# A change to a kernel

A Trainium2 kernel in raw Bass. Each change is traced through the code before it is run; then its result is given, and at the end why.

## The inputs

From the reference program:

~~~python
D_MODEL = 1024
BATCH = 1
SEQ = 512
DEPTH = 2
N_A = DEPTH // 2
N_B = DEPTH - N_A
POOL_WINDOWS = (2, 4, 8, 16)
POOL_GROUP = D_MODEL // len(POOL_WINDOWS)
N_HEADS = 16
HEAD_DIM = 64
N_KV_GROUPS = 4
HEADS_PER_GROUP = N_HEADS // N_KV_GROUPS
CMP_STRIDE = 16
CMP_LEN = 2 * CMP_STRIDE
CMP_HIDDEN = 128
SLC_BLOCK = 64
N_SELECT = 16
WINDOW = 512
Q_BLOCK = 64
N_BRANCH = 3
ROPE_THETA = 500000.0
ROT_DIM = HEAD_DIM // 4
D_FF = 2816
CONV_W = 3
PLE_DIM = 256
EPS = 1e-6
NEG = -1e30
FORCE_SCORE = 1e4
N_Q_HEADS = 8
N_KV_HEADS = 2
GROUP = N_Q_HEADS // N_KV_HEADS
WINDOW_2 = 128
ATTN_BLOCK = WINDOW_2
Q_WIDTH = N_Q_HEADS * HEAD_DIM
KV_WIDTH = N_KV_HEADS * HEAD_DIM
NUM_BUCKETS = 32
MAX_DISTANCE = 128
CONV_CHANNELS = D_MODEL // 2
CONV_WIDTH = 31
EVEN_IN = Q_WIDTH + 2 * KV_WIDTH + 2 * CONV_CHANNELS
EVEN_CAT = Q_WIDTH + CONV_CHANNELS
LRU_WIDTH = D_MODEL
LRU_HEADS = 8
LRU_BLOCK = LRU_WIDTH // LRU_HEADS
LRU_CONV_WIDTH = 4
RG_LRU_C = 8.0
RMS_EPS = 1e-6
LN_EPS = 1e-5
def setup_inputs(seed=0):
    out = dict(first_inputs(seed))
    for name, value in second_inputs(seed + 1).items():
        if name != "x":
            out[name + "_2"] = value
    return out
def setup_inputs(seed=0):
    import zlib
    import numpy as np
    out = dict(_drawn_inputs(seed))
    spreads = {}
    factors = {'norm_kv': 4.431,
     'cmp_pos_k': 8.0,
     'ffn_conv_b': 2.669,
     'norm_ple': 5.079,
     'norm_ffn1_2': 4.685,
     'norm_mix_2': 3.375,
     'norm_ffn2_2': 5.568,
     'attn_sinks_2': 27.675,
     'conv_ln_g_2': 22.066,
     'conv_ln_b_2': 22.727,
     'gate_a_b_2': 47.764,
     'gate_x_b_2': 31.503,
     'norm_final_2': 22.041,
     'conv_b_b_2': 8.0,
     'lru_conv_b_2': 4.387,
     'rel_bias_2': 3.17}
    for name, (base, spread) in spreads.items():
        noise = np.random.default_rng([zlib.crc32(name.encode()), seed]).standard_normal(out[name].shape)
        drawn = base * np.exp(spread * noise) if base else spread * noise
        out[name] = jnp.asarray(drawn.astype(out[name].dtype))
    for name, factor in factors.items():
        out[name] = (out[name] * factor).astype(out[name].dtype)
    return out
~~~

## The kernel

This version passes the check below. Parts that the changes do not touch are left out, as marked.

~~~python
from contextlib import ExitStack
import concourse.bass as bass
import numpy as np
from concourse import mybir
F32 = mybir.dt.float32
F32R = mybir.dt.float32r
BF16 = mybir.dt.bfloat16
I32 = mybir.dt.int32
ALU = mybir.AluOpType
ACT = mybir.ActivationFunctionType
AX = mybir.AxisListType.X
P = 128
T = 512
NT = T // P
D = 1024
ND = D // P
DFF = 2816
NF = DFF // P
HALF_F = NF // 2
SLOT = 16
# ... lines 21 to 24 left out
QK_SCALE = HD ** -0.5
# ... lines 26 to 31 left out
TAPS = 31
PAD = 3
CC = 4
BLOCK_F = 383
MAGIC = 12582912.0
TWO_PI = float(2 * np.pi)
PI32 = 3.1415925
C1 = 6.28125
C2 = float(np.float32(np.floor((TWO_PI - C1) * 2 ** 20) / 2 ** 20))
C3 = float(np.float32(TWO_PI - C1 - C2))
# ... lines 42 to 73 left out
PREPS = ["up0", "ple0", "kv", "up1", "ple1", "final1", "up2", "mixe", "up3", "up4", "mixo", "up5", "final2"]
GAIN = {"up0": "ffn0", "ple0": "ple0", "kv": "kv", "up1": "ffn1", "ple1": "ple1", "up2": "ffn2", "mixe": "mixe",
        "up3": "ffn3", "up4": "ffn4", "mixo": "mixo", "up5": "ffn5"}
PREP_OF = {n: i for i, n in enumerate(PREPS)}
H_COUNT = {}
_at = 0
for _name in PREPS:
    H_COUNT[_name] = _at
# ... lines 82 to 89 left out
STAGE_ORDER = []
# ... lines 91 to 97 left out
NEXT_PREP = {"pool": "up0", "down0": "ple0", "ple0": "kv", "wout0": "up1", "down1": "ple1", "ple1": "final1",
             "final1": "up2", "down2": "mixe", "wout1": "up3", "down3": "up4", "down4": "mixo", "wout2": "up5",
             "down5": "final2"}
BAND = P + CS
# ... lines 102 to 104 left out
ROPE_FREE = [FREE0["kproj"] + 5 + _r for _r in range(4)] + [None] + [FREE0["qproj"] + 1 + _r for _r in range(8)]
# ... lines 106 to 109 left out
T_ORDER = (0, 2, 3, 1)
USES = ((0,), (1,), (2, 3))
SLOTS = 4
CS_BANKS = (2, 3, 4, 7)
FLIP_BANKS = (1, 2, 7, 3)
ACC_BANKS = {1: 5, 2: 6}
Q_BANKS = (0, 1, 6)
# ... lines 117 to 123 stand in the diff
for _t in range(TAPS - 1 - FIRST_TAPS):
    TAP_STEPS += [(1, FIRST_TAPS + _t), (2, _t)]
TAP_STEPS += [(2, _t) for _t in range(TAPS - 1 - FIRST_TAPS, TAPS - 1)]
TAP_STEPS += [(CC - 1, _t) for _t in range(PE_TAPS, TAPS)]
TAP_PLACE = {_s: _i for _i, _s in enumerate(TAP_STEPS)}
IN_BANK = sum(EIN_TAPS.values()) + 6
MOVED_AT = {_c: 1 + max(_i for _i, _s in enumerate(TAP_STEPS[:IN_BANK]) if _s[0] == _c) for _c in (1, 2)}
# ... lines 131 to 140 left out
def pairs(eng, n, body, peel=0):
    if n > 2:
        for i in range(peel):
            body(i)
        with eng.Fori(peel, n - 1) as i:
            body(i)
        body(n - 1)
    else:
        for i in range(n):
            body(i)
def build(nc, a, stop_after=None):
    with ExitStack() as ctx:
        def sb(name, shape, dt=F32, to=ctx):
            return to.enter_context(nc.sbuf_tensor(name, shape, dt))
        def sem(name):
            return ctx.enter_context(nc.semaphore(name))
# ... lines 157 to 161 left out
        with ExitStack() as part:
            eprobs = [sb(f"eprobs{i}", [P, NT, 2 * P], to=part) for i in range(3)]
            eturned = [sb(f"eturned{i}", [P, 7 * P], to=part) for i in range(3)]
        h_hi = sb("h_hi", [P, ND, T], F32R)
# ... lines 166 to 170 left out
        rs = sb("rs", [P, T])
# ... lines 172 to 175 left out
        sq = sb("sq", [P, T])
        silu_g = sb("silu_g", [P, T])
# ... lines 178 to 180 left out
        eps = sb("eps", [P, 2])
# ... lines 182 to 199 left out
        with ExitStack() as part:
# ... lines 201 to 228 left out
            with ExitStack() as sub:
                rcos = sb("rcos", [P, T], to=sub)
                rsin = sb("rsin", [P, T], to=sub)
            o_f = [sb(f"o_f{i}", [P, T], to=part) for i in range(2)]
        with ExitStack() as part:
            beyond_act = sb("beyond_act", [P, 2 * NF * T], to=part)
            g_hi = sb("g_hi", [P, EARLY, T], F32R, to=part)
            g_lo = sb("g_lo", [P, EARLY, T], F32R, to=part)
            rs_one = sb("rs_one", [P, T], to=part)
            eps_ones = sb("eps_ones", [P, P], to=part)
            eps_two = sb("eps_two", [P, 1], to=part)
            gain_two = sb("gain_two", [P, ND], to=part)
        with ExitStack() as part:
            e_hi = sb("e_hi", [P, ND, T], F32R, to=part)
            with ExitStack() as sub:
                ebias = sb("ebias", [P, 8, 2 * P], to=sub)
                relb = sb("relb", [32, 8], to=sub)
                onehot = sb("onehot", [32, BLOCK_F + 1], to=sub)
                outside = sb("outside", [8, BLOCK_F + 1], to=sub)
                diag = sb("diag", [8, BLOCK_F + 1], to=sub)
                flip = sb("flip", [P, P], to=sub)
# ... lines 250 to 254 left out
            glu = sb("glu", [P, CC, TAPS - 1 + T], to=part)
            cy = sb("cy", [P, CC, T], to=part)
# ... lines 257 to 272 left out
        bank = [ctx.enter_context(nc.psum_tensor(f"bank{i}", [P, T], F32)) for i in range(8)]
        STAT, CONV_A, CONV_G, MISC, LN = 4, 5, 6, 7, 7
# ... lines 275 to 284 left out
        h_hi_done, h_lo_done = sem("h_hi_done"), sem("h_lo_done")
        sq_done, sq_added = sem("sq_done"), sem("sq_added")
        stat_done, root_done, rs_done = sem("stat_done"), sem("root_done"), sem("rs_done")
        seeded, tapped, silu_done, hid_done = sem("seeded"), sem("tapped"), sem("silu_done"), sem("hid_done")
        act_hi_done, act_lo_done = sem("act_hi_done"), sem("act_lo_done")
# ... lines 290 to 298 left out
        h2_hi_done, h2_lo_done = sem("h2_hi_done"), sem("h2_lo_done")
# ... lines 300 to 314 left out
        qk_done, max_done, nmax_done, exp_done = sem("qk_done"), sem("max_done"), sem("nmax_done"), sem("exp_done")
        fac_done, turned = sem("fac_done"), sem("turned")
        kept_a, pv_done = sem("kept_a"), sem("pv_done")
        o_hi_done, o_lo_done = sem("o_hi_done"), sem("o_lo_done")
        e_loaded, diag_mm, diag_vec, diag_out, diag_in, flipped, bias_kept = (
# ... lines 320 to 326 stand in the diff
        ln_mm, ln_vec, ln_sq, ln_act, ln_hi, ln_lo = (
            sem(n) for n in ("ln_mm", "ln_vec", "ln_sq", "ln_act", "ln_hi", "ln_lo"))
# ... lines 329 to 333 left out
        gel_done, y_done, y_hi, y_lo, e_norm, glu_zero = (sem(n) for n in ("gel_done", "y_done", "y_hi", "y_lo", "e_norm", "glu_zero"))
        out_ready, stored = sem("out_ready"), sem("stored")
        fold_set, sq_sum_two = sem("fold_set"), hid[:, 1]
        def input_of(n, k):
            return (g_hi[:, k], g_lo[:, k]) if n == 2 and k < EARLY else (h_hi[:, k], h_lo[:, k])
# ... lines 339 to 344 stand in the diff
            return vec[:, at:at + 1] if isinstance(at, int) else vec[:, bass.ds(at, 1)]
        enabled = STAGE_ORDER if stop_after is None else STAGE_ORDER[:STAGE_ORDER.index(stop_after) + 1]
        n_jobs = max([J0[s] + JOBS_OF[s] for s in enabled if s in J0])
# ... lines 348 to 351 left out
        def _(sp):
# ... lines 353 to 381 left out
            def load_all(stage):
                n = JOBS_OF[stage]
                if n < 8 or stage == "ple0":
                    for q in range(n):
                        load(stage, q, q)
                        if (stage, q) == ("kproj", 1):
# ... lines 388 to 394 stand in the diff
            for stage in enabled:
                if stage == "pool":
# ... lines 397 to 402 left out
                if stage in ("down0", "down1"):
                    l = int(stage[-1])
                    sp.wait_ge(hid_done, NF * (l + 1))
# ... lines 406 to 429 left out
        def _(pe):
# ... lines 431 to 458 left out
            def stats_of_both(stage):
                pe.wait_ge(fold_set, 2)
                pe.wait_ge(sq_added, 9 * (PREP_OF[stage] + 1))
# ... lines 462 to 464 left out
            def up(n):
                stage = f"up{n}"
                def body(i):
                    for u in range(2):
                        f, slot = 2 * i + u, (J0[stage] + u) % 2
                        pe.wait_ge(w_lo_done, J0[stage] + f + 1)
                        for g in range(2):
                            pe.wait_ge(acc_free, FREE0[stage] + 2 * f + g - 3)
                            for k in range(ND):
                                if u == 0 and g == 0:
                                    pe.wait_ge(h_lo_done, H_COUNT[stage] + k + 1)
# ... lines 476 to 482 stand in the diff
                stage, nxt = f"down{n}", NEXT_PREP[f"down{n}"]
                pe.wait_ge(acc_free, FREE0[stage] - 2)
                def body(i):
                    for u in range(4):
                        m, half, slot = 2 * i + u // 2, u % 2, (J0[stage] + u) % 2
# ... lines 488 to 500 stand in the diff
                def body(i):
                    for u in range(2):
# ... lines 503 to 505 left out
                        for k in range(ND):
                            if u == 0:
                                pe.wait_ge(h_lo_done, H_COUNT[stage] + k + 1)
                            mm = three(bank[2 * u][:], *tile_of(slot, k), h_hi[:, k], h_lo[:, k], k == 0, k == ND - 1)
                        mm.then_inc(seg_done, 1)
                        if isinstance(i, int) and m == 0:
# ... lines 512 to 660 left out
            def attention():
# ... lines 662 to 669 left out
                def qk(u, i):
                    s, b, g = unit(u)
                    t = T_ORDER[i]
                    n, cols = (t + 1) * P, slice(t * P, (t + 1) * P)
                    if u == 0 and i == 0:
                        pe.wait_ge(k_done, 8)
                        pe.wait_ge(k_hi_done, 16)
                        pe.wait_ge(k_lo_done, 8)
                        pe.wait_ge(acc_free, FREE0["qproj"] + 8)
                    if b == 0 and i == 0 and s < 12:
                        pe.wait_ge(q_lo_done, s + 1)
                    if b == 0 and i == 0 and s >= 12:
                        pe.wait_ge(cos_mul, 13 + s - 11)
                    if u >= 1:
                        pe.wait_ge(u_exp, 4 * (u - 1) + i + 1)
                    elif i == 1:
                        pe.wait_ge(cs_vec, CS_SHIFTED)
                    out = bank[t][:, 0:n]
                    pe.matmul(out, oq[:, s, cols], kst[:, b, g, 0, 0:n], start=True, stop=False)
                    pe.matmul(out, oq[:, s, cols], kst[:, b, g, 1, 0:n], start=False, stop=False)
                    pe.matmul(bank[t][:, cols], mask_bf[:, 0], mask_bf[:, 1], start=False, stop=True).then_inc(u_qk, 1)
                def turn(u, x):
                    n = 3 * u + x
                    if x == 0:
                        pe.wait_ge(u_scaled, NT * (u + 1))
                    if n >= 2:
                        pe.wait_ge(u_lo, n - 1)
                    else:
                        pe.wait_ge(cs_lo, n + 1)
                    for kb in USES[x]:
                        for t in range(kb, NT):
                            at, to = t * (t + 1) // 2 * P + kb * P, use_at(x, kb) + (t - kb) * P
                            mm = pe.transpose(bank[4 + n % 2][:, to:to + P], probs[u % 3][:, at:at + P], ident[:])
                    mm.then_inc(u_turned, 1)
                def pv(u, x):
                    s, b, g = unit(u)
                    n, out = 3 * u + x, bank[6 + s % 2]
                    if b == 0 and x == 0 and s >= 2:
                        pe.wait_ge(o_sum, s - 1)
                    if n == 0:
                        pe.wait_ge(acc_free, FREE0["vproj"] + NT)
                        pe.wait_ge(cs_lo, NT)
                    pe.wait_ge(u_lo, n + 1)
                    for kb in USES[x]:
                        at = n % SLOTS * T + use_at(x, kb)
                        wide = slice(at, at + (NT - kb) * P)
                        pe.matmul(out[:, kb * P:T], vst[:, kb, b, g], p_hi_ring[:, wide], start=b == 0 and kb == 0, stop=False)
                        mm = pe.matmul(out[:, kb * P:T], vst[:, kb, b, g], p_lo_ring[:, wide], start=False, stop=False)
                    mm.then_inc(u_pv, 1)
# ... lines 719 to 725 left out
                for u in range(UNITS + 4):
                    now, back, last = u < UNITS, 2 <= u < UNITS + 2, 3 <= u < UNITS + 3
# ... lines 728 to 751 left out
            def even():
# ... lines 753 to 780 left out
                def qk(u, t):
                    r, half = u // 2, u % 2
                    lo, n = (0, P) if t == 0 else ((t - 1) * P, 2 * P)
                    cols = slice(2 * P - n, 2 * P)
                    if u == 0 and t == 0:
# ... lines 786 to 794 stand in the diff
                def turn(u, x):
                    if x == 0:
                        pe.wait_ge(e_norm, 4 * (u + 1))
                    if u >= 1:
                        pe.wait_ge(kept_a, 2 * (u - 1) + x + 1)
                    elif x == 0:
                        pe.wait_ge(v_kept, 2)
                    else:
                        pe.wait_ge(y_tap, MOVED_AT[1])
                    for kb in (2 * x, 2 * x + 1):
                        for t in range(kb, min(kb + 2, NT)):
                            to, at = (kb % 2 * 2 + t - kb) * P, P if t == kb else 0
                            mm = pe.transpose(bank[4 + x][:, to:to + P], eprobs[u % 3][:, t, at:at + P], ident[:])
                    mm.then_inc(turned, 1)
                def pv(u, x):
                    r, half = u // 2, u % 2
                    if half == 0 and x == 0:
                        if r:
                            pe.wait_ge(o_lo_done, ND + r)
                        else:
                            pe.wait_ge(y_tap, MOVED_AT[2])
                    pe.wait_ge(kept_a, 2 * u + x + 1)
                    for kb in (2 * x, 2 * x + 1):
                        n, at = min(2, NT - kb) * P, x * 4 * P + kb % 2 * 2 * P
                        mm = pe.matmul(bank[6][:, kb * P:kb * P + n], vz[:, half, kb], eturned[u % 3][:, at:at + n],
                                       start=half == 0 and kb == 0, stop=half == 1 and kb == NT - 1, skip_group_check=True)
                    mm.then_inc(pv_done, 1)
                def taps(first, last):
                    for tap in range(first, min(last, PE_TAPS)):
                        if tap == 0:
                            pe.wait_ge(taps_made, 1)
                            pe.wait_ge(glu_zero, 1)
                            pe.wait_ge(glu_done, CC)
                        mm = pe.matmul(bank[MISC][:], tap_diag[:, tap], glu[:, CC - 1, tap:tap + T], start=tap == 0,
                                       stop=tap == PE_TAPS - 1)
                        if tap == PE_TAPS - 1:
                            mm.then_inc(y_made, 1)
                def layer_sums(i):
                    if i == 0:
                        pe.wait_ge(y_tap_first, TAPS - 1)
                        pe.wait_ge(y_tap, len(TAP_STEPS))
                    else:
                        pe.wait_ge(ln_vec, CC)
                    for c in range(CC):
                        if i:
                            pe.wait_ge(ln_sq, c + 1)
                        mm = pe.matmul(bank[LN][:], ones[:], (cy[:, c], squares_of[c])[i], start=c == 0, stop=c == CC - 1)
                    mm.then_inc(ln_mm, 1)
                made = 0
# ... lines 844 to 870 stand in the diff
                stage = "wout1"
                j = J0[stage]
                pe.wait_ge(w_lo_done, j + 1)
                for part, chunks in enumerate((range(CC, ND), range(CC))):
                    for n in range(2):
                        for k in chunks:
                            if n == 0:
                                if part == 0:
                                    pe.wait_ge(ln_lo, k - CC + 1)
# ... lines 880 to 887 left out
            def odd():
                def lru_gates(c):
                    if c == 0:
                        pe.wait_ge(w_lo_done, J0["lgate"] + 2)
                        pe.wait_ge(root_done, PREP_OF["mixo"] + 1)
# ... lines 893 to 954 left out
        def _(act):
# ... lines 956 to 1196 left out
            def attention():
# ... lines 1198 to 1235 left out
                for u in range(UNITS + 6):
                    now, back = u < UNITS, 2 <= u < UNITS + 2
# ... lines 1238 to 1266 left out
            def even():
                def first_products(start, end):
# ... lines 1269 to 1278 stand in the diff
                    if c == 0:
                        root("mixe")
# ... lines 1281 to 1283 left out
                    if 1 <= c < 4:
                        act.wait_ge(glu_done, c)
                        to = cy[:, 0] if c == 1 else bank[ACC_BANKS[c - 1]][:]
                        act.activation(to, glu[:, c - 1, TAPS - 1:], ACT.Identity, bias=col("cb_b", c - 1),
                                       scale=col("cb_w", (TAPS - 1) * CC + c - 1)).then_inc(y_seed, 1)
                    if c >= 1:
                        first_products(6 * (c - 1), 6 * c)
                act.activation(ident_r[:], ident[:], ACT.Copy).then_inc(ident_kept, 1)
                for i in range(4):
                    act.wait_ge(flipped, i + 1)
                    act.activation(eb_hi[:, 2 * i:2 * i + 2].rearrange("p h s -> p (h s)"), bank[FLIP_BANKS[i]][:], ACT.Copy,
                                   scale=1.0 / QK_SCALE).then_inc(bias_hi, 1)
# ... lines 1296 to 1298 left out
                for half in range(2):
                    cols = slice(half * HD, (half + 1) * HD)
                    act.activation(vz[:, half, :, cols], bank[4][:].rearrange("p (t q) -> p t q", t=NT)[:, :, cols], ACT.Copy)\
                        .then_inc(v_kept, 1)
# ... lines 1303 to 1313 stand in the diff
                    act.wait_ge(turned, 2 * u + x + 1)
                    if u >= 3:
                        act.wait_ge(pv_done, 2 * (u - 3) + x + 1)
                    at, n = x * 4 * P, E_SPANS[x]
                    act.activation(eturned[u % 3][:, at:at + n], bank[4 + x][:, 0:n], ACT.Copy).then_inc(kept_a, 1)
# ... lines 1319 to 1354 stand in the diff
            def odd():
                def split_gate_weights(g):
                    j = J0["lgate"] + g
                    act.wait_ge(w_loaded[j % 2], 16 * (j // 2 + 1))
                    act.activation(lg_hi[g][:], w_raw[j % 2][:, 0:ND * P], ACT.Copy).then_inc(w_hi_done, 1)
                def seed(c):
                    act.wait_ge(acc_free, FREE0["rec"] + c + 1)
                    act.activation(rc[:, c], taps_in[:, c % 2, PAD:], ACT.Identity, bias=col("lru_b", c),
                                   scale=col("lru_w", 3 * ND + c)).then_inc(r_seed, 1)
                def hi_of_rec(c):
                    act.wait_ge(r_tap, 3 * c + 3)
                    act.activation(r_hi[:, c], rc[:, c], ACT.Copy).then_inc(rc_hi, 1)
                def gates_of(c):
                    for g, (to, bias) in enumerate(((ra, "ga_b"), (ri, "gx_b"))):
                        act.wait_ge(lgate_done, 2 * c + g + 1)
                        act.activation(to[:, c], bank[4 + (2 * c + g) % 4][:], ACT.Sigmoid, bias=col(bias, c)).then_inc(g_sig, 1)
# ... lines 1371 to 1471 left out
        def _(dve):
# ... lines 1473 to 1597 left out
            def down(n):
# ... lines 1599 to 1601 left out
                def body(i):
# ... lines 1603 to 1633 left out
            def ple(l):
# ... lines 1635 to 1649 left out
                for m in range(ND):
                    u = m % 2
                    dve.wait_ge(seg_done, s0 + 2 * m + 1)
                    dve.tensor_tensor(ple_t[:, u], bank[2 * u][:], rs[:], ALU.mult).then_inc(acc_free, 1)
# ... lines 1654 to 1657 left out
                    add_to_x(nxt, m, ple_t[:, u], 1.0)
                    if 1 <= m < ND - 1:
# ... lines 1660 to 1667 stand in the diff
                    for m in range(EARLY, ND):
                        lo_of_two(m)
            def key_lo(m):
                dve.wait_ge(h2_hi_done, m + 1)
# ... lines 1672 to 1699 stand in the diff
                    dve.wait_ge(trig_step, 11)
                    dve.tensor_scalar(ang[3][:], ang[3][:], PI32, -PI32, ALU.min, ALU.max).then_inc(trig_step, 1)
            def rope_start(r, acc):
                if r >= 2:
                    dve.wait_ge(roped, r - 1)
                if r < 5:
                    dve.tensor_tensor(hid[:, r % 2], acc, rs[:], ALU.mult).then_inc(acc_free, 1)
                else:
                    dve.scalar_tensor_tensor(out=hid[:, r % 2], in0=acc, scalar=QK_SCALE, in1=rs[:], op0=ALU.mult,
# ... lines 1709 to 1933 left out
            def even():
                tapped_now = 0
                def conv_taps(count, end=2 * (TAPS - 1)):
                    nonlocal tapped_now
                    count = min(count, end - tapped_now)
                    for i in range(tapped_now, tapped_now + count):
                        c, tap = TAP_STEPS[i]
                        if (c, tap - 1) in TAP_PLACE:
                            dve.wait_ge(y_tap, TAP_PLACE[c, tap - 1] + 1)
                        else:
                            dve.wait_ge(glu_zero, 1)
                            dve.wait_ge(glu_done, c + 1)
                            dve.wait_ge(y_seed, c + 1)
                        held = c in ACC_BANKS and i < MOVED_AT[c]
                        acc = bank[ACC_BANKS[c]][:] if held else cy[:, c]
                        out = acc if held and i < MOVED_AT[c] - 1 else cy[:, c]
                        dve.scalar_tensor_tensor(out=out, in0=glu[:, c, tap:tap + T], scalar=col("cb_w", tap * CC + c),
                                                 in1=acc, op0=ALU.mult, op1=ALU.add).then_inc(y_tap, 1)
                    tapped_now += count
                dve.memset(glu[:, :, 0:TAPS - 1], 0.0).then_inc(glu_zero, 1)
                for q in range(6):
# ... lines 1955 to 1966 left out
                    if q == 4:
                        dve.wait_ge(e_loaded, 16 * 5)
                        dve.wait_ge(diag_mm, 1)
                        dve.tensor_tensor(diag[:], bank[MISC][0:8, 0:BLOCK_F + 1], outside[:], ALU.add).then_inc(diag_vec, 1)
# ... lines 1971 to 1975 left out
                for half in range(2):
                    rows = slice(half * HD, (half + 1) * HD)
                    dve.tensor_tensor(kz[rows, half], bank[0][rows], rs[rows], ALU.mult).then_inc(k_kept, 1)
# ... lines 1979 to 1986 left out
                conv_taps(6)
                dve.wait_ge(seg_done, SEG0["einv"] + 2)
                dve.tensor_tensor(hid[:, 0], bank[4][:], rs[:], ALU.mult).then_inc(acc_free, 1)
# ... lines 1990 to 1999 stand in the diff
                        dve.tensor_scalar(st[:, 1], st[:, 0], QK_SCALE, nsinks[:, u:u + 1], ALU.mult, ALU.min).then_inc(nmax_done, 1)
                def factor(u):
                    st = estat[:, u % 2]
                    dve.wait_ge(exp_done, 5 * (u + 1))
                    if u >= 2:
                        dve.wait_ge(e_norm, 4 * (u - 1))
                    dve.tensor_tensor(st[:, 2], st[:, 2], st[:, 0], ALU.add).then_inc(fac_done, 1)
                    dve.wait_ge(fac_done, 2 * u + 1)
                    dve.reciprocal(st[:, 3], st[:, 2]).then_inc(fac_done, 1)
                def keep_o(r):
                    dve.wait_ge(o_hi_done, ND + r + 1)
                    dve.tensor_tensor(e_lo[:, r], bank[6][:], e_hi[:, r].bitcast(F32), ALU.subtract)\
# ... lines 2012 to 2045 stand in the diff
            def lam_factors():
                lam = vec[:, VC["lam"]:VC["lam"] + ND]
                count = 0
                def step(ins):
                    nonlocal count
                    ins.then_inc(lam_vec, 1)
                    count += 1
                    dve.wait_ge(lam_vec, count)
                step(dve.scalar_tensor_tensor(out=lt[:, 0], in0=lam, scalar=-1.0, in1=lam, op0=ALU.mult, op1=ALU.max))
                dve.wait_ge(lam_act, 1)
                step(dve.tensor_scalar(lt[:, 2], lt[:, 1], 2.0, None, ALU.add))
# ... lines 2057 to 2202 left out
        def _(pool):
            def clear(prep):
                n = PREP_OF[prep]
                if n:
                    pool.wait_ge(stat_done, n)
# ... lines 2208 to 2213 stand in the diff
            def squares(prep):
                clear(prep)
                for m in range(ND):
                    add(prep, m)
            def squares_of_both():
                clear("final1")
# ... lines 2220 to 2225 stand in the diff
                    pool.wait_ge(sq_done, done + 2 * m + 2)
                    pool.wait_ge(sq_added, added + 2 * m + 2)
                    pool.tensor_tensor(sq_sum_two, sq_sum_two, silu_g[:], ALU.add).then_inc(sq_added, 1)
            def split_hidden(n):
                def body(i):
                    for u in range(2):
                        f = 2 * i + u
                        pool.wait_ge(act_hi_done, NF * n + f + 1)
                        pool.tensor_tensor(act_lo[:, f], hid[:, u], act_hi[:, f].bitcast(F32), ALU.subtract)\
                            .then_inc(act_lo_done, 1)
                pairs(pool, NF // 2, body)
            def down(n):
                prep = NEXT_PREP[f"down{n}"]
# ... lines 2239 to 2256 left out
            def attention():
# ... lines 2258 to 2278 left out
                for u in range(UNITS + 6):
                    if 1 <= u <= UNITS:
                        s, b, g = unit(u - 1)
                        st = stat4[:, (u - 1) % 2]
# ... lines 2283 to 2287 left out
                        for t in T_ORDER:
                            at, n = t * (t + 1) // 2 * P, (t + 1) * P
                            e = probs[(u - 1) % 3][:, at:at + n]
                            pool.tensor_scalar(e, e, st[:, 3, t:t + 1], 1.0, ALU.mult, ALU.mult).then_inc(u_scaled, 1)
# ... lines 2292 to 2296 left out
            def even():
                pool.wait_ge(h_lo_done, H_COUNT["mixe"] + 1)
                pool.memset(kz[:], 0.0).then_inc(zeroed, 1)
                pool.memset(vz[:], 0.0).then_inc(zeroed, 1)
                at = VC["cb_w"] + CC - 1
                taps = vec[:, at:at + CC * (PE_TAPS - 1) + 1:CC].unsqueeze(2).broadcast_to([P, PE_TAPS, P])
                pool.tensor_tensor(tap_diag[:], ident[:].unsqueeze(1).broadcast_to([P, PE_TAPS, P]), taps, ALU.mult)\
# ... lines 2304 to 2306 left out
                pool.wait_ge(y_seed, 1)
                for tap in range(TAPS - 1):
# ... lines 2309 to 2315 stand in the diff
                        e = eprobs[u % 3][:, t, P if t == 0 else 0:]
                        pool.tensor_scalar(e, e, estat[:, u % 2, 3, t:t + 1], 1.0, ALU.mult, ALU.mult).then_inc(e_norm, 1)
                pool.wait_ge(ln_mm, 2)
            def odd():
# ... lines 2320 to 2329 left out
                def decayed(c):
                    pool.wait_ge(l_ra, c + 1)
                    pool.tensor_scalar(ra[:, c], ra[:, c], -1.0, 1.0, ALU.mult, ALU.add).then_inc(l_decay, 1)
# ... lines 2333 to 2384 left out
    half = HD // 8
# ... lines 2386 to 2398 left out
        count = np.minimum(np.arange(BAND) + 1, w).astype(np.float32)
# ... lines 2400 to 2467 left out
    kv = a["w_kv"]
# ... lines 2469 to 2481 left out
    glu = np.stack([ga, gb], 1).transpose(0, 2, 1, 3, 4).reshape(4, P, SLOT * P)
# ... lines 2483 to 2519 left out
~~~

## The check

Each version is built for the chip and then run in the instruction-level simulator with its race detector on. The run must end, and the outputs must be finite and agree with the reference within bounds. A version can fail by a data race, a semaphore race, a deadlock, NaN or inf, wrong values, a read of memory that it has not written, or a refusal by the build. The simulator fills memory that was never written with NaN and refuses most reads of bytes that still belong to an earlier tile.

## Change 1, to the kernel above

~~~diff
--- before.py
+++ after.py
@@ -117,7 +117,8 @@
 E_UNITS = 8
 E_SPANS = (4 * P, 3 * P)
 PE_TAPS = 21
-TAPS_AT, TAPS_EACH, LN_AT = 0, 6, (5, 7)
+TAPS_AT, TAPS_EACH, LN_AT, SEED_AT = 0, 7, (4, 6), 3
+SCORE_AT = ((0, 0, P), (0, P, 2 * P), (1, 0, 2 * P), (1, 2 * P, 2 * P))
 UNITS = 2 * NH
 FIRST_TAPS, EIN_TAPS = 8, {2: 8, 3: 8, 4: 8, 5: 7}
 TAP_STEPS = [(1, _t) for _t in range(FIRST_TAPS)]
@@ -320,7 +321,8 @@
             sem(n) for n in ("e_loaded", "diag_mm", "diag_vec", "diag_out", "diag_in", "flipped", "bias_kept"))
         glu_sig, glu_done, y_seed, y_tap, y_tap_first, y_made = (
             sem(n) for n in ("glu_sig", "glu_done", "y_seed", "y_tap", "y_tap_first", "y_made"))
-        y_part, part_of_tap = sem("y_part"), (sq[:], silu_g[:])
+        y_part = sem("y_part")
+        part_of_tap = [eprobs[i][:, 2 * j:2 * j + 2].rearrange("p t s -> p (t s)") for i in range(3) for j in range(2)]
         v_turned = sem("v_turned")
         bias_hi, ident_kept, taps_made, zeroed = sem("bias_hi"), sem("ident_kept"), sem("taps_made"), sem("zeroed")
         k_kept, v_kept = sem("k_kept"), sem("v_kept")
@@ -339,6 +341,9 @@
         partner_of = (sq_sum, sq)
         query_of = [qr[c % 3][:] for c in range(ND - 1)] + [taps_in[:, 0, PAD:]]
         y_of = [hid[:, 0], hid[:, 1], sq[:], silu_g[:], taps_in[:, 0, PAD:], taps_in[:, 1, PAD:], hid[:, 0], hid[:, 1]]
+        def score_of(u, t):
+            b, at, n = SCORE_AT[t]
+            return bank[2 * (u % 2) + b][:, at:at + n]
         squares_of = (hid[:, 0], hid[:, 1], sq[:], silu_g[:])
         def col(name, m):
             at = VC[name] + m
@@ -388,7 +393,7 @@
                             load_attention_tables()
                         for r in SWAPS.get((stage, q), ()):
                             swap_halves(r)
-                        if stage == "ple0" and q == 4 and "kproj" in enabled:
+                        if stage == "ple0" and q == 3 and "kproj" in enabled:
                             sp.dma_start(pos_i[:], a["positions"].broadcast_to([P, T])).then_inc(pos_loaded, 16)
                 else:
                     pairs(sp, n // 2, lambda i: [load(stage, 2 * i + u, u) for u in range(2)])
@@ -476,7 +481,7 @@
                                 mm = three(bank[2 * u + g][:], *tile_of(slot, g * ND + k), *input_of(n, k),
                                            k == 0, k == ND - 1)
                             mm.then_inc(seg_done, 1)
-                            if isinstance(i, int) and 2 * f + g == (1 if n == 0 else 0):
+                            if isinstance(i, int) and 2 * f + g == (1 if n in (0, 2) else 0):
                                 (stats_of_both if n == 2 else stats)(stage)
                 pairs(pe, NF // 2, body, peel=1)
             def down(n):
@@ -488,13 +493,17 @@
                         pe.wait_ge(w_lo_done, J0[stage] + 4 * i + u + 1)
                         if half == 0:
                             pe.wait_ge(x_ready, x_before(nxt) + m - 1)
-                        pe.wait_ge(act_lo_done, NF * n + HALF_F * (half + 1) + 1)
+                        piece_by_piece = isinstance(i, int) and i == 0 and u == 1
+                        if not piece_by_piece:
+                            pe.wait_ge(act_lo_done, NF * n + HALF_F * (half + 1) + 1)
                         for k in range(HALF_F):
                             kk = half * HALF_F + k
+                            if piece_by_piece:
+                                pe.wait_ge(act_lo_done, NF * n + kk + 2)
                             mm = three(bank[u // 2][:], *tile_of(slot, k), act_hi[:, kk], act_lo[:, kk],
                                        kk == 0, kk == NF - 1)
                         mm.then_inc(seg_done, 1)
-                pairs(pe, ND // 2, body)
+                pairs(pe, ND // 2, body, peel=1)
             def ple(l):
                 stage = f"ple{l}"
                 pe.wait_ge(x_ready, x_before(stage) + ND - 1)
@@ -786,9 +795,9 @@
                         pe.wait_ge(bias_kept, 4)
                         pe.wait_ge(ident_kept, 1)
                         pe.wait_ge(k_kept, 2)
-                    if u >= 1:
-                        pe.wait_ge(exp_done, 5 * (u - 1) + t + 1)
-                    out = bank[t][:, 0:n]
+                    if u >= 2 and t % 2 == 0:
+                        pe.wait_ge(exp_done, 5 * (u - 2) + t + 2)
+                    out = score_of(u, t)
                     pe.matmul(out, ident_r[:], eb_hi[:, u, cols], start=True, stop=False)
                     pe.matmul(out, ident_r[:], eb_lo[:, u, cols], start=False, stop=False)
                     pe.matmul(out, eq[:, r, t * P:(t + 1) * P], kz[:, half, lo:lo + n], start=False, stop=True).then_inc(qk_done, 1)
@@ -844,27 +853,18 @@
                 for u in range(E_UNITS + 3):
                     now, back, last = u < E_UNITS, 2 <= u < E_UNITS + 2, u >= 3
                     if now:
-                        qk(u, 0)
-                        qk(u, 1)
+                        for t in range(NT):
+                            qk(u, t)
                     if u == 0:
                         turn_values()
-                    if back:
-                        turn(u - 2, 0)
-                    if last:
-                        pv(u - 3, 0)
-                    if u >= TAPS_AT:
-                        taps(made, made + TAPS_EACH // 2)
-                        made += TAPS_EACH // 2
-                    if now:
-                        qk(u, 2)
-                        qk(u, 3)
-                    if back:
-                        turn(u - 2, 1)
-                    if last:
-                        pv(u - 3, 1)
-                    if u >= TAPS_AT:
-                        taps(made, made + TAPS_EACH - TAPS_EACH // 2)
-                        made += TAPS_EACH - TAPS_EACH // 2
+                    for x in range(2):
+                        if back:
+                            turn(u - 2, x)
+                        if last:
+                            pv(u - 3, x)
+                        count = TAPS_EACH // 2 + x * (TAPS_EACH % 2)
+                        taps(made, made + count)
+                        made += count
                     if u in LN_AT:
                         layer_sums(LN_AT.index(u))
             def even_output():
@@ -1269,10 +1269,9 @@
                     for tap in range(start, end):
                         if tap == 0:
                             act.wait_ge(glu_zero, 1)
-                            act.wait_ge(sq_added, 9 * (PREP_OF["mixe"] + 1))
-                        if tap >= 2:
-                            act.wait_ge(y_tap_first, tap - 1)
-                        act.activation(part_of_tap[tap % 2], glu[:, 0, tap:tap + T], ACT.Copy, scale=col("cb_w", tap * CC))\
+                        if tap >= 6:
+                            act.wait_ge(y_tap_first, tap - 5)
+                        act.activation(part_of_tap[tap % 6], glu[:, 0, tap:tap + T], ACT.Copy, scale=col("cb_w", tap * CC))\
                             .then_inc(y_part, 1)
                 for c in range(6):
                     split_w(J0["ein"] + c + 1)
@@ -1303,11 +1302,13 @@
                 def exps(u):
                     st = estat[:, u % 2]
                     act.wait_ge(nmax_done, u + 1)
+                    if u == 0:
+                        act.wait_ge(y_tap_first, TAPS - 1)
                     if u >= 3:
                         act.wait_ge(turned, 2 * (u - 2))
                     for t in range(NT):
                         n = P if t == 0 else 2 * P
-                        act.activation(eprobs[u % 3][:, t, 2 * P - n:], bank[t][:, 0:n], ACT.Exp, bias=st[:, 1, t:t + 1],
+                        act.activation(eprobs[u % 3][:, t, 2 * P - n:], score_of(u, t), ACT.Exp, bias=st[:, 1, t:t + 1],
                                        scale=QK_SCALE, accum_out=st[:, 2, t:t + 1]).then_inc(exp_done, 1)
                     act.activation(st[:, 0], st[:, 1], ACT.Exp, bias=sinks[:, u:u + 1]).then_inc(exp_done, 1)
                 def keep(u, x):
@@ -1319,36 +1320,34 @@
                 def silu_of(c):
                     act.wait_ge(ln_vec, CC + 2 + c)
                     act.activation(cy[:, c], cy[:, c], ACT.Silu, bias=col("ln_b", c), scale=col("ln_g", c)).then_inc(ln_act, 1)
+                def cast_of(c):
+                    act.wait_ge(ln_act, 2 + c)
+                    act.activation(e_hi[:, CC + c], cy[:, c], ACT.Copy).then_inc(ln_hi, 1)
                 for u in range(E_UNITS + 4):
                     now, back = u < E_UNITS, 2 <= u < E_UNITS + 2
-                    if back:
-                        keep(u - 2, 0)
                     if u >= 5 and u % 2 == 1:
                         r = (u - 5) // 2
                         act.wait_ge(pv_done, 4 * (r + 1))
                         act.activation(e_hi[:, r], bank[6][:], ACT.Copy).then_inc(o_hi_done, 1)
+                    if u == SEED_AT:
+                        act.wait_ge(y_made, 1)
+                        act.activation(cy[:, CC - 1], bank[MISC][:], ACT.Identity, bias=col("cb_b", CC - 1)).then_inc(y_seed, 1)
+                    if back:
+                        keep(u - 2, 0)
+                        keep(u - 2, 1)
                     if u == LN_AT[1] + 1:
-                        silu_of(0)
-                    if back:
-                        keep(u - 2, 1)
+                        act.wait_ge(ln_mm, 2)
+                        act.activation(rs[:], bank[LN][:], ACT.Sqrt, bias=eps[:, 1:2], scale=1.0 / (CC * P)).then_inc(ln_act, 1)
                     if now:
                         exps(u)
-                    if u == LN_AT[0] - 2:
-                        act.wait_ge(y_made, 1)
-                        act.activation(cy[:, CC - 1], bank[MISC][:], ACT.Identity, bias=col("cb_b", CC - 1)).then_inc(y_seed, 1)
                     if u == LN_AT[0] + 1:
                         for c in range(CC):
                             act.wait_ge(ln_vec, c + 1)
                             act.activation(squares_of[c], cy[:, c], ACT.Square).then_inc(ln_sq, 1)
-                    if u == LN_AT[1]:
-                        act.wait_ge(ln_mm, 2)
-                        act.activation(rs[:], bank[LN][:], ACT.Sqrt, bias=eps[:, 1:2], scale=1.0 / (CC * P)).then_inc(ln_act, 1)
-                    if u == LN_AT[1] + 1:
-                        for c in range(CC):
-                            if c:
-                                silu_of(c)
-                            act.wait_ge(ln_act, 2 + c)
-                            act.activation(e_hi[:, CC + c], cy[:, c], ACT.Copy).then_inc(ln_hi, 1)
+                    if u in (LN_AT[1] + 2, LN_AT[1] + 3):
+                        for c in (0, 1) if u == LN_AT[1] + 2 else (2, 3):
+                            silu_of(c)
+                            cast_of(c)
             def lam_exp():
                 act.wait_ge(lam_vec, 1)
                 act.activation(lt[:, 1], lt[:, 0], ACT.Exp, scale=-1.0).then_inc(lam_act, 1)
@@ -1660,8 +1659,7 @@
                         split_w(j0 + m + 2)
                     if l == 0:
                         key_lo(m)
-                        if 2 <= m < 6:
-                            angles(m - 2)
+                        angles(m)
                     elif m < EARLY:
                         lo_of_two(m)
                 if l == 1:
@@ -1672,28 +1670,30 @@
                 dve.scalar_tensor_tensor(out=h2_lo[:, m], in0=x[:, m], scalar=col("kv", m),
                                          in1=h2_hi[:, m].bitcast(F32), op0=ALU.mult, op1=ALU.subtract).then_inc(h2_lo_done, 1)
             def angles(part):
-                if part == 0:
+                if part == 1:
                     dve.memset(kcT[:], 0.0).then_inc(trig_step, 1)
                     dve.memset(taps_in[:, :, PAD:], 0.0).then_inc(cmp_vec, 1)
-                if part == 1:
+                if part == 2:
                     dve.wait_ge(pos_loaded, 16)
                     dve.tensor_copy(ang[0][:], pos_i[:]).then_inc(trig_step, 1)
                     dve.wait_ge(trig_step, 2)
                     dve.tensor_scalar(ang[1][:], ang[0][:], col("freq", 0), None, ALU.mult).then_inc(trig_step, 1)
+                if part == 3:
                     dve.wait_ge(trig_step, 3)
                     dve.tensor_scalar(ang[0][:], ang[1][:], 1.0 / TWO_PI, MAGIC, ALU.mult, ALU.add).then_inc(trig_step, 1)
                     dve.wait_ge(trig_step, 4)
                     dve.tensor_scalar(ang[0][:], ang[0][:], -MAGIC, None, ALU.add).then_inc(trig_step, 1)
-                if part == 2:
-                    for i, c in enumerate((C1, C2, C3)):
+                for i, c in enumerate((C1, C2, C3)):
+                    if part == 4 + i // 2:
                         dve.wait_ge(trig_step, 5 + i)
                         dve.scalar_tensor_tensor(out=ang[2 if i == 2 else 1][:], in0=ang[0][:], scalar=-c, in1=ang[1][:],
                                                  op0=ALU.mult, op1=ALU.add).then_inc(trig_step, 1)
-                if part == 3:
+                if part == 6:
                     dve.wait_ge(trig_step, 8)
                     dve.tensor_scalar(ang[2][:], ang[2][:], PI32, -PI32, ALU.min, ALU.max).then_inc(trig_step, 1)
                     dve.wait_ge(trig_step, 9)
                     dve.tensor_scalar(ang[0][:], ang[2][:], np.pi / 2, -TWO_PI, ALU.is_gt, ALU.mult).then_inc(trig_step, 1)
+                if part == 7:
                     dve.wait_ge(trig_step, 10)
                     dve.scalar_tensor_tensor(out=ang[3][:], in0=ang[2][:], scalar=np.pi / 2, in1=ang[0][:], op0=ALU.add,
                                              op1=ALU.add).then_inc(trig_step, 1)
@@ -1990,10 +1990,9 @@
                 split_w(J0["wout1"])
                 def maxima(u, ts):
                     st = estat[:, u % 2]
+                    dve.wait_ge(qk_done, 4 * u + ts[-1] + 1)
                     for t in ts:
-                        dve.wait_ge(qk_done, 4 * u + t + 1)
-                        dve.tensor_reduce(st[:, 0, t:t + 1], bank[t][:, 0:P if t == 0 else 2 * P], AX, ALU.max, negate=True)\
-                            .then_inc(max_done, 1)
+                        dve.tensor_reduce(st[:, 0, t:t + 1], score_of(u, t), AX, ALU.max, negate=True).then_inc(max_done, 1)
                     if NT - 1 in ts:
                         dve.wait_ge(max_done, 4 * u + 4)
                         dve.wait_ge(diag_vec, 2)
@@ -2012,34 +2011,30 @@
                         .then_inc(o_lo_done, 1)
                 for u in range(E_UNITS + 4):
                     now = u < E_UNITS
+                    limit = len(TAP_STEPS) if u >= SEED_AT else 2 * (TAPS - 1)
+                    if u >= 5 and u % 2 == 1:
+                        keep_o((u - 5) // 2)
                     if now:
                         maxima(u, (0, 1))
-                    all_taps = len(TAP_STEPS) if u >= LN_AT[0] - 1 else 2 * (TAPS - 1)
-                    if u >= 5 and u % 2 == 1:
-                        conv_taps(1, all_taps)
-                        keep_o((u - 5) // 2)
-                        conv_taps(3, all_taps)
-                    else:
-                        conv_taps(4, all_taps)
-                    if now:
+                        conv_taps(1, limit)
                         maxima(u, (2, 3))
-                    conv_taps(4, all_taps)
-                    if now:
-                        factor(u)
-                    if u == LN_AT[0]:
-                        conv_taps(len(TAP_STEPS), len(TAP_STEPS))
+                    if u == LN_AT[0] + 1:
                         dve.wait_ge(ln_mm, 1)
                         for c in range(CC):
                             dve.scalar_tensor_tensor(out=cy[:, c], in0=bank[LN][:], scalar=-1.0 / (CC * P), in1=cy[:, c],
                                                      op0=ALU.mult, op1=ALU.add).then_inc(ln_vec, 1)
-                    if u == LN_AT[1]:
+                    if u == LN_AT[1] + 1:
                         dve.wait_ge(ln_act, 1)
                         dve.reciprocal(rs[:], rs[:]).then_inc(ln_vec, 1)
+                    conv_taps(7 if u < LN_AT[0] else len(TAP_STEPS), limit)
+                    if now:
+                        factor(u)
+                    if u == LN_AT[1] + 1:
                         dve.wait_ge(ln_vec, CC + 1)
                         for c in range(CC):
                             dve.tensor_tensor(cy[:, c], cy[:, c], rs[:], ALU.mult).then_inc(ln_vec, 1)
-                    if u == LN_AT[1] + 1:
-                        for c in range(CC):
+                    if u in (LN_AT[1] + 2, LN_AT[1] + 4):
+                        for c in (0, 1) if u == LN_AT[1] + 2 else (2, 3):
                             dve.wait_ge(ln_hi, c + 1)
                             dve.tensor_tensor(e_lo[:, CC + c], cy[:, c], e_hi[:, CC + c].bitcast(F32), ALU.subtract)\
                                 .then_inc(ln_lo, 1)
@@ -2208,6 +2203,8 @@
                 pool.memset(sq_sum[:], 0.0).then_inc(sq_added, 1)
             def add(prep, m):
                 n = PREP_OF[prep]
+                if prep == "kv":
+                    pool.wait_ge(h2_lo_done, m + 1)
                 pool.wait_ge(sq_done, ND * n + m + 1)
                 pool.wait_ge(sq_added, 9 * n + m + 1)
                 pool.tensor_tensor(sq_sum[:], sq_sum[:], sq[:], ALU.add).then_inc(sq_added, 1)
@@ -2220,6 +2217,8 @@
                 pool.memset(sq_sum_two, 0.0).then_inc(sq_added, 1)
                 done, added = ND * PREP_OF["final1"], 9 * PREP_OF["final1"]
                 for m in range(ND):
+                    if m == ND - 1:
+                        pool.wait_ge(h_lo_done, H_COUNT["up2"] + ND)
                     pool.wait_ge(sq_done, done + 2 * m + 1)
                     pool.wait_ge(sq_added, added + 2 * m + 1)
                     pool.tensor_tensor(sq_sum[:], sq_sum[:], sq[:], ALU.add).then_inc(sq_added, 1)
@@ -2309,7 +2308,7 @@
                     pool.wait_ge(y_part, tap + 1)
                     if tap:
                         pool.wait_ge(y_tap_first, tap)
-                    pool.tensor_tensor(cy[:, 0], cy[:, 0], part_of_tap[tap % 2], ALU.add).then_inc(y_tap_first, 1)
+                    pool.tensor_tensor(cy[:, 0], cy[:, 0], part_of_tap[tap % 6], ALU.add).then_inc(y_tap_first, 1)
                 for u in range(E_UNITS):
                     pool.wait_ge(fac_done, 2 * u + 2)
                     for t in range(NT):
~~~

### Trace

1. The hunks, in order.
- Constants: TAPS_EACH 7, LN_AT (4, 6), new SEED_AT 3, new SCORE_AT.
- `part_of_tap` leaves `sq`/`silu_g` for six 2 KiB slices of `eprobs`.
- `score_of` puts scores in banks 0,1 (even u) or 2,3 (odd u).
- The `pos_i` load moves to q == 3.
- `up`: the stats place for n == 2 moves to index 1.
- `down`: peel 1, with a finer `act_lo_done` wait in its second segment.
- PE `qk`: wait on `exp_done` of u-2, and the loop is regrouped.
- ACT `first_products`: the `sq_added` wait goes, and the ring is six deep.
- ACT `exps`: new `y_tap_first` wait. The ACT loop moves the seed, sqrt, silu and cast.
- DVE: `angles` over seven parts, and `maxima`, taps and layer norm moved.
- Pool: waits on `h2_lo_done` and `h_lo_done`, and ring index % 6.

2. Scores. t = 0 takes bank b columns 0:128 and t = 1 takes 128:384 of the same bank. t = 2 and 3 take 0:256 and 256:512 of the next. Each fits 512 fp32. Does the second `start=True` spoil the first group? The Trainium skill's PSUM page says `first_mm` clears bits and leaves data. t = 0 has had its third product, with `stop=True`, before t = 1 starts on the in-order PE, so no sum is lost.

3. Bank collisions on the scores. `maxima(u, (0, 1))` now waits `qk_done` >= 4u + 2, so PE has left that bank, and (2, 3) waits 4u + 4. At u = 2, t = 0, PE waits `exp_done` >= 2, which is exps t = 0,1 of unit 0. At t = 2 it waits >= 4, which is t = 2,3. For u = 7 the values are 27 and 29, both inside unit 5's five increments (26 to 30). Exps of u follow `nmax_done` u + 1, hence the maxima. u = 1 has no exp wait, but its banks 2,3 are covered by `bias_kept` 4, taken at u = 0. This closes.

4. Convolution counts. TAP_STEPS has 8 + 44 + 8 + 10 = 70 entries. IN_BANK = 31 + 6 = 37. The last c = 1 step below 37 is index 36, so MOVED_AT[1] = 37 and MOVED_AT[2] = 36. DVE enters the loop with 37 done if the omitted calls issue 31, as IN_BANK implies. Then u = 0 gives 45, u = 1 gives 53, and u = 2 is capped at 60. u = 3 gives 68 and u = 4 gives 70.

5. Does the seed deadlock? At u = 3, DVE's first c = 3 step needs `y_seed` 4. ACT issues it at the top of u = 3 after `y_made` 1. PE does 3 + 4 taps per u, so 21 taps end at PE u = 2. PE u = 2 needs exps of 0, `e_norm` 4 and `y_tap` 37. None of those needs the seed. It closes.

6. Layer norm. PE `layer_sums(0)` at the end of u = 4 waits `y_tap` 70, which DVE issues before factor(4), while PE's qk(4) precedes it. DVE at u = 5 finishes `maxima(5, ...)` and waits `ln_mm` 1. ACT squares after exps(5). PE `layer_sums(1)` at u = 6 needs `ln_vec` 4 and `ln_sq` 4, both from u = 5. ACT at u = 7 waits `ln_mm` 2 before exps(7). DVE at u = 7 waits `ln_act` 1 after maxima(7), and PE reaches qk(7) after the sums. No cycle.

7. Tail. `ln_vec` reaches 4 + 1 + 4 = 9. `silu_of(c)` waits 6 + c, at most 9. `cast_of(c)` waits `ln_act` 2 + c, which is the sqrt plus c + 1 silus. ACT handles c = 0,1 at u = 8 and c = 2,3 at u = 9. DVE subtracts at u = 8 and u = 10, and the loop runs to 11. Closed.

8. `down`: in the peeled body u = 1 has half = 1 and kk = 11..21, waiting NF*n + 13 .. NF*n + 23. The old wait was NF*n + 11*2 + 1 = NF*n + 23, the same last value, so the count carries an extra 1. Per chunk kk + 2 is the same offset. u = 3 keeps the full wait. Closed.

9. `angles`: steps count 1 (m = 1), 2 and 3 (m = 2), 4 and 5 (m = 3), 6 and 7 (m = 4), 8 (m = 5), 9 and 10 (m = 6), 11 and 12 (m = 7). The waits 2, 3, 4, 5, 6, 7, 8, 9, 10, 11 each meet the step before. The load lines for `pos_i` storage are left out, so its earlier issue cannot be judged. The extra Pool waits on `h2_lo_done` and `h_lo_done` only add order, and DVE makes the key lows in the same m loop.

10. The ring. ACT writes slot tap % 6 after `y_tap_first` >= tap - 5. For tap 6 that is 1, so Pool has read slot 0. For tap 29 it is 24, so tap 23's read of slot 5 is done. Pool waits `y_part` tap + 1. Exps(0) waits `y_tap_first` 30 before overwriting `eprobs[0]`. The ring itself is sound. The rearranged slice 2j:2j+2 of [P, 4, 256] is 512 contiguous floats, matching [P, T].

11. Whose bytes are those? The allocations read `with ExitStack() as part:` `eprobs = [sb(f"eprobs{i}", [P, NT, 2 * P], to=part) ...]`, `eturned`, and then, outside the block, `h_hi = sb("h_hi", [P, ND, T], F32R)`. The stack has closed, so `h_hi` starts where `eprobs0` started. Each `eprobs` is 4*256*4 = 4096 bytes, three make 12288, and each `h_hi` chunk is 2048 bytes. So `part_of_tap[i]` is exactly the bytes of `h_hi[:, i]` for i = 0..5.

12. Is `h_hi` still live when ACT writes? In the ACT loop `for c in range(6): split_w(J0["ein"] + c + 1)`, `first_products(6 * (c - 1), 6 * c)` runs for c = 1..5. At c = 1 it has waited `glu_done` 1 and `glu_zero` only, so just the first input chunk pair is finished. The ein weights for later jobs are still being split, and later chunks of the convolution, then q, k and v, remain. The mixe prep is counted by `h_lo_done` with `H_COUNT["mixe"]`, the counter of `h_hi`/`h_lo`. PE's ein lines are left out, but the printed ple stage reads `h_hi[:, k], h_lo[:, k]` under that counter.

13. Does any printed wait hold the write back? The removed `sq_added` wait concerned `sq`. Tap 0 now has only `glu_zero` and `glu_done`. `y_tap_first` orders Pool against ACT, and says nothing of PE. Before the change `eprobs` was first written by exps(0), after `nmax_done` 1, which follows qk(0) on PE, behind the ein matmuls. That order protected the alias, and the new writes come before it. So ACT writes these bytes with no order against PE's reads of `h_hi[:, 0..5]` for the remaining ein jobs.

14. Weighing. The score banks, seed, layer norm and `down` counts all close. The fault is the tap products placed in `eprobs` while the aliased `h_hi` feeds the rest of the input projection. On a chip q, k, v and later chunks could also be wrong, but in the check the unordered ACT write against PE reads is met first. The forecast is a data race, with the residual doubt on the unprinted ein lines.

Verdict before the run: it fails with a data race (chance of passing: 8 in 100).

### Result

The version failed with a data race.

~~~text
RaceCondition: Single-core race (core 0)
WRITE(eprobs0) without proper synchronization with prior op READ(h_hi) which is PE instruction #7206, but this WRITE is only synchronized with PE instructions through #7203.
Prior Instruction I-6121 :  PE Matmult out=[dt.float32@bank0_set:[[512, 128], [1, 512]]] in=[dt.float32r@h_hi_set:[[4096, 128], [1, 512]], dt.float32r@w_lo0_set:[[2048, 128], [1, 128]]] start_tensor_calc=False stop_tensor_calc=False tile_size=(128, 128) tile_position=(0, 0) 
Current Instruction I-11866 : ACT Activation wait:S[glu_zero]>=1 out=[dt.float32@eprobs0_set:[[1024, 128], [1, 512]]] in=[dt.float32@glu_set:[[2168, 128], [1, 512]], 0, dt.float32@vec_set+480:[[681, 128], [1, 1]], 0] func=ActivationFunctionType.Copy  update:S[y_part]++1
~~~

## Trying a fix

Steps 11 to 13 found this fault. I-11866, ACT's `Copy` into `eprobs0`, waits only for `glu_zero`; PE's I-6121, instruction #7206, still reads `h_hi`, while the write is ordered only after PE's #7203. The products need storage outside `h_hi`: `sq` and `silu_g`, guarded by `sq_added`.

~~~diff
--- before.py
+++ after.py
@@ -323,5 +323,5 @@
             sem(n) for n in ("glu_sig", "glu_done", "y_seed", "y_tap", "y_tap_first", "y_made"))
         y_part = sem("y_part")
-        part_of_tap = [eprobs[i][:, 2 * j:2 * j + 2].rearrange("p t s -> p (t s)") for i in range(3) for j in range(2)]
+        part_of_tap = (sq[:], silu_g[:])
         v_turned = sem("v_turned")
         bias_hi, ident_kept, taps_made, zeroed = sem("bias_hi"), sem("ident_kept"), sem("taps_made"), sem("zeroed")
@@ -1270,7 +1270,8 @@
                         if tap == 0:
                             act.wait_ge(glu_zero, 1)
-                        if tap >= 6:
-                            act.wait_ge(y_tap_first, tap - 5)
-                        act.activation(part_of_tap[tap % 6], glu[:, 0, tap:tap + T], ACT.Copy, scale=col("cb_w", tap * CC))\
+                            act.wait_ge(sq_added, 9 * (PREP_OF["mixe"] + 1))
+                        if tap >= 2:
+                            act.wait_ge(y_tap_first, tap - 1)
+                        act.activation(part_of_tap[tap % 2], glu[:, 0, tap:tap + T], ACT.Copy, scale=col("cb_w", tap * CC))\
                             .then_inc(y_part, 1)
                 for c in range(6):
@@ -2309,5 +2310,5 @@
                     if tap:
                         pool.wait_ge(y_tap_first, tap)
-                    pool.tensor_tensor(cy[:, 0], cy[:, 0], part_of_tap[tap % 6], ALU.add).then_inc(y_tap_first, 1)
+                    pool.tensor_tensor(cy[:, 0], cy[:, 0], part_of_tap[tap % 2], ALU.add).then_inc(y_tap_first, 1)
                 for u in range(E_UNITS):
                     pool.wait_ge(fac_done, 2 * u + 2)
~~~

No tap product touches `eprobs` now. Tap 0 waits until Pool has finished the squares in `sq`; tap n waits for `y_tap_first` n - 1, so Pool has read its slot. The two slots are next written by the layer-norm squares, after PE waits for `y_tap_first` 30. The wait in `exps(0)` stays and is met. The remaining risk is a second fault in the moved score, seed or layer-norm steps, whose counts close on recounting. Chance of passing: 84 in 100.

The patched version passed the check.

The run confirms that moving the products back to `sq` and `silu_g` removes the race, and that the rest of the change passes beside it; the patched version was not run on a chip. It is a cure. It gives up the six-deep ring: ACT may again be only two products ahead of Pool. The wait for `y_tap_first` 30 in `exps(0)` guarded only that ring in `eprobs`. It is now more order than the products need; a version without it was not run.

## Why change 1 failed

An engine's write to bytes that two tensors share must be ordered, directly or through a chain of waits, after every earlier read and write of those bytes by another engine under either name. The sharing shows in the code's allocation and in the message, which names one tensor for the write and the other for the read.

In the passing kernel the products lay in `sq` and `silu_g`. There `eprobs` was first written in `exps(0)`, behind `nmax_done` and so behind `qk(0)` on PE.

A chip could be harmed too: the Trainium skill's overview page says that engines run in parallel and that unsynchronised access is a real hazard. The chip case was not run.

The trace in hindsight. The forecast was right, by the true cause. Steps 11 to 13 decided it: the alias, the early write at c = 1, and the missing order against PE.

Step 12's "`glu_done` 1 and `glu_zero` only" was too strong and rested on left-out lines, since `split_w`, `root("mixe")` and unprinted lines run before it; the message bears out its conclusion that PE reads of `h_hi` are left unordered. Step 3's `bias_kept` closure and step 4's 31 earlier taps also lean on left-out lines. The patched version passed with the moved scores, seed, layer norm, `down` and `angles` as changed, and no second fault appeared behind the first. Step 14's wrong q, k and v were not observed: the check stopped at the race, and the chip case was not run.

To carry over. When scratch products move into a buffer allocated in a closed `ExitStack`, find which tensors share its bytes and check that the new first write is ordered after their earlier reads and writes on every engine, not merely after the buffer's own users. A chain of waits through other engines is enough.
